# A change to a kernel

A Trainium2 kernel in raw Bass for eight cores. Each change is traced through the code before it is run; then its result is given, and at the end why.

## The inputs

From the reference program:

~~~python
D_MODEL = 1024
BATCH = 16
SEQ = 2048
DEPTH = 1
HEAD_DIM = 64
HEADS_PER_GROUP = 4
ATTN_GROUPS = ((128, 1), (512, 4), (2048, 16))
N_ATTN_HEADS = HEADS_PER_GROUP * len(ATTN_GROUPS)
ATTN_OUT_W = HEADS_PER_GROUP * HEAD_DIM
ROPE_DIM = HEAD_DIM // 4
ROPE_THETA = 500000.0
BLOCK = 128
SSM_CH_PER_GROUP = 16
SSM_GROUPS = 32
SSM_W = SSM_CH_PER_GROUP * SSM_GROUPS
SSM_STATE = 64
D_FF = -(-8 * D_MODEL // (3 * 256)) * 256
QKV_W = 3 * N_ATTN_HEADS * HEAD_DIM
GATE_W = 2 * D_MODEL
IN_W = QKV_W + SSM_W + GATE_W
RMS_EPS = 1e-6
NEG_INF = -1e30
def setup_inputs(seed: int = 0) -> dict:
    key = jax.random.key(seed)
    ks = jax.random.split(key, 24)
    f32 = jnp.float32
    nrm = lambda k, shape, scale: jax.random.normal(k, shape, f32) * scale
    x = jax.random.normal(ks[0], (BATCH, SEQ, D_MODEL), f32)
    norm_mix_g = 1.0 + nrm(ks[1], (DEPTH, D_MODEL), 0.05)
    w_in = nrm(ks[2], (DEPTH, D_MODEL, IN_W), D_MODEL ** -0.5)
    n_idx = jnp.arange(SSM_STATE, dtype=f32)
    ssm_a_re = -0.5 * jnp.exp(nrm(ks[3], (DEPTH, SSM_GROUPS, SSM_STATE), 0.05))
    ssm_a_im = math.pi * n_idx + nrm(ks[4], (DEPTH, SSM_GROUPS, SSM_STATE), 0.01)
    ssm_log_dt = jax.random.uniform(ks[5], (DEPTH, SSM_GROUPS), f32, math.log(1e-3), math.log(1e-1))
    ssm_b_re = nrm(ks[6], (DEPTH, SSM_GROUPS, SSM_STATE, SSM_CH_PER_GROUP), (2.0 * SSM_CH_PER_GROUP) ** -0.5)
    ssm_b_im = nrm(ks[7], (DEPTH, SSM_GROUPS, SSM_STATE, SSM_CH_PER_GROUP), (2.0 * SSM_CH_PER_GROUP) ** -0.5)
    ssm_c_re = nrm(ks[8], (DEPTH, SSM_GROUPS, SSM_CH_PER_GROUP, SSM_STATE), SSM_STATE ** -0.5)
    ssm_c_im = nrm(ks[9], (DEPTH, SSM_GROUPS, SSM_CH_PER_GROUP, SSM_STATE), SSM_STATE ** -0.5)
    ssm_d = nrm(ks[10], (DEPTH, SSM_GROUPS, SSM_CH_PER_GROUP), 1.0)
    w_glu = nrm(ks[11], (DEPTH, SSM_W, 2 * D_MODEL), SSM_W ** -0.5)
    w_attn_out = nrm(ks[12], (DEPTH, ATTN_OUT_W, D_MODEL), ATTN_OUT_W ** -0.5)
    w_out = nrm(ks[13], (DEPTH, D_MODEL, D_MODEL), D_MODEL ** -0.5)
    norm_ffn_g = 1.0 + nrm(ks[14], (DEPTH, D_MODEL), 0.05)
    w_ffn_gate = nrm(ks[15], (DEPTH, D_MODEL, D_FF), D_MODEL ** -0.5)
    w_ffn_up = nrm(ks[16], (DEPTH, D_MODEL, D_FF), D_MODEL ** -0.5)
    w_ffn_down = nrm(ks[17], (DEPTH, D_FF, D_MODEL), D_FF ** -0.5)
    norm_final_g = 1.0 + nrm(ks[18], (D_MODEL,), 0.05)
    return {"x": x, "norm_mix_g": norm_mix_g, "w_in": w_in,
            "ssm_a_re": ssm_a_re, "ssm_a_im": ssm_a_im, "ssm_log_dt": ssm_log_dt,
            "ssm_b_re": ssm_b_re, "ssm_b_im": ssm_b_im, "ssm_c_re": ssm_c_re,
            "ssm_c_im": ssm_c_im, "ssm_d": ssm_d, "w_glu": w_glu,
            "w_attn_out": w_attn_out, "w_out": w_out, "norm_ffn_g": norm_ffn_g,
            "w_ffn_gate": w_ffn_gate, "w_ffn_up": w_ffn_up, "w_ffn_down": w_ffn_down,
            "norm_final_g": norm_final_g}
~~~

## The kernel

This version passes the check below. Parts that the changes do not touch are left out, as marked.

~~~python
import math
from contextlib import ExitStack
import numpy as np
import ml_dtypes
import concourse.bass as bass
import concourse.mybir as mybir
from concourse.bass_utils import run_bass_kernel_spmd
F32 = mybir.dt.float32
BF16 = mybir.dt.bfloat16
AF = mybir.ActivationFunctionType
ALU = mybir.AluOpType
NCORES = 8
S = 2048
D = 1024
NSEQ = 2
# ... lines 16 to 19 left out
L = 16
NJ = L + 1
MAT_W = 5120
MAT_M3, MAT_M4, MAT_A, MAT_B = 1536, 2560, 3584, 4096
BLOCKS = []
# ... lines 25 to 29 left out
NBLK = len(BLOCKS)
# ... lines 31 to 37 left out
def build_program():
    nc = bass.Bass("TRN2", target_bir_lowering=False)
    def din(name, shape, dt=F32):
        return nc.dram_tensor(name, list(shape), dt, kind="ExternalInput").ap()
    x = din("x", [NSEQ * S, D])
    wqkv = din("wqkv", [3, 128, 8 * 768])
# ... lines 44 to 48 left out
    gains = din("gains", [3, D])
    s_lam = din("s_lam", [128, 96])
# ... lines 51 to 58 stand in the diff
    c_ropec = din("c_ropec", [128, 768])
    c_ropes = din("c_ropes", [128, 768])
# ... lines 61 to 64 left out
    ssm_mats = nc.dram_tensor("ssm_mats", [8, 128, MAT_W], BF16).ap()
    ssm_tab = nc.dram_tensor("ssm_tab", [2, 128, 4096], F32).ap()
    with ExitStack() as top:
        top.enter_context(nc.allow_non_contiguous_dma(reason="strided token rows"))
        sg = Signals(nc, top)
        def sb(st, name, shape, dt):
            return st.enter_context(nc.sbuf_tensor(name, list(shape), dt))
        banks = [top.enter_context(nc.psum_tensor(f"bank{i}", [128, 512], F32)) for i in range(8)]
# ... lines 73 to 79 stand in the diff
        ropec = sb(top, "ropec", [128, 768], F32)
        ropes = sb(top, "ropes", [128, 768], F32)
# ... lines 82 to 90 left out
        def at(name, kb, cols, dt=BF16):
            return nc.alloc_sbuf_tensor_at(name, [128, cols], dt, offset=Z0 + int(kb * 1024))
# ... lines 93 to 101 left out
        wqs = [at(f"wg{i}", kb, 8 * 768) for i, kb in enumerate((92, 0))]
# ... lines 103 to 119 left out
        s_bs = at("s_bs", 68, 1024, F32)
        t5 = at("t5", 72, 512, F32)
        t6 = at("t6", 74, 512, F32)
        lam = at("lam", 76.5, 96, F32)
        dts, lrdt, tht, w1, w2, w3, nr, fre, fms = (at(n_, 76.875 + 0.125 * i, 32, F32)
                                                    for i, n_ in enumerate(("dts", "lrdt", "tht", "w1", "w2", "w3", "nr", "fre", "fms")))
# ... lines 126 to 133 stand in the diff
        s_ds = at("s_ds", 138.5, 128, F32)
        E = at("E", 12, 4 * NJ * 16, F32)
# ... lines 136 to 143 left out
        Y = at("Y", 61, 8192)
        U = at("U", 171, 8192)
# ... lines 146 to 178 left out
        CR, CS = s_cs[:, 0:512], s_cs[:, 512:1024]
        B1, B2 = s_bs[:, 0:512], s_bs[:, 512:1024]
# ... lines 181 to 186 stand in the diff
            return ap.rearrange("p (g c) -> p g c", g=32)
        def bc16(ap):
            return ap.unsqueeze(2).to_broadcast([128, 32, 16])
        def powers(t, o, n):
# ... lines 191 to 217 stand in the diff
            e.activation(out=MAG[:], in_=MAG[:], func=AF.Exp)
            e.wait_ge(sg["s_ang"], 1)
            e.activation(out=PI[:], in_=ANG[:], func=AF.Sin, scale=6.2831845)
            e.activation(out=KT[:], in_=ANG[:], func=AF.Abs).then_inc(sg["s_func"], 1)
            e.wait_ge(sg["s_func"], 2)
            e.activation(out=PR[:], in_=KT[:], func=AF.Sin, scale=-6.2831845, bias=HALFPI).then_inc(sg["s_func"], 1)
        done = [0]
        def dve_setup_powers(e):
            def step(ins):
                ins.then_inc(sg["s_step"], 1)
                done[0] += 1
                e.wait_ge(sg["s_step"], done[0])
# ... lines 230 to 242 stand in the diff
            step(e.tensor_tensor(out=w1[:], in0=lr, in1=lr, op=ALU.mult))
            step(e.tensor_tensor(out=w2[:], in0=li, in1=li, op=ALU.mult))
# ... lines 245 to 249 left out
            e.tensor_scalar(out=PRs[:], in0=PR[:], scalar1=SGN1, scalar2=None, op0=ALU.mult).then_inc(sg["s_powers"], 1)
            e.tensor_scalar(out=PIs[:], in0=PI[:], scalar1=SGN, scalar2=None, op0=ALU.mult).then_inc(sg["s_powers"], 1)
# ... lines 252 to 261 left out
        def dve_setup_b(e):
            def step(ins):
# ... lines 264 to 270 stand in the diff
            step(e.tensor_tensor(out=g16(t5[:]), in0=g16(B2), in1=bc16(fre[:]), op=ALU.mult))
            step(e.tensor_tensor(out=g16(t6[:]), in0=g16(B1), in1=bc16(fms[:]), op=ALU.mult))
            step(e.memset(BX[:, 512:528], 0.0))
            e.tensor_tensor(out=BYs[:], in0=t5[:], in1=t6[:], op=ALU.subtract).then_inc(sg["s_powers"], 1)
            e.wait_ge(sg["s_powers"], 3)
        def dve_table_step(e, ch, k):
# ... lines 277 to 283 stand in the diff
                e.wait_ge(sg["s_tstep"], 3 * ch + 1)
                e.tensor_scalar(out=tkk[:], in0=tang[:], scalar1=MAGIC, scalar2=-MAGIC, op0=ALU.add, op1=ALU.add).then_inc(sg["s_tstep"], 1)
            else:
                e.wait_ge(sg["s_tstep"], 3 * ch + 2)
                e.tensor_tensor(out=tang[:], in0=tang[:], in1=tkk[:], op=ALU.subtract).then_inc(sg["s_tstep"], 1)
        def act_tables(e, ch):
            e.wait_ge(sg["s_tstep"], 3 * ch + 3)
            e.activation(out=tkk[:], in_=tang[:], func=AF.Sin, scale=SGN2PI).then_inc(sg["s_tfunc"], 1)
            e.wait_ge(sg["s_tfunc"], 3 * ch + 1)
            e.activation(out=tang[:], in_=tang[:], func=AF.Abs).then_inc(sg["s_tfunc"], 1)
            e.wait_ge(sg["s_tfunc"], 3 * ch + 2)
            e.activation(out=tang[:], in_=tang[:], func=AF.Sin, scale=-6.2831845, bias=HALFPI).then_inc(sg["s_tfunc"], 1)
        def sp_tables(e, ch):
            e.wait_ge(sg["s_tfunc"], 3 * ch + 3)
            e.dma_start(out=ssm_tab[0, :, ch * 2048:(ch + 1) * 2048], in_=tang[:]).then_inc(sg["s_tab_out"], 16)
            e.dma_start(out=ssm_tab[1, :, ch * 2048:(ch + 1) * 2048], in_=tkk[:]).then_inc(sg["s_tab_out"], 16)
        def dve_q_step(e, o, k):
            q4 = tq[:].rearrange("p (g s c) -> p g s c", g=4, s=L)
            r4 = tr[:].rearrange("p (g s c) -> p g s c", g=4, s=L)
            if k == 0:
                if o >= 1:
                    e.wait_ge(sg["s_q"], o)
                e.tensor_tensor(out=q4, in0=chans(BX, o, L), in1=powers(PR, o, L), op=ALU.mult).then_inc(sg["s_qstep"], 1)
            elif k == 1:
                e.tensor_tensor(out=r4, in0=chans(BYs, o, L), in1=powers(PIs, o, L), op=ALU.mult).then_inc(sg["s_qstep"], 1)
            else:
                e.wait_ge(sg["s_qstep"], 2 * o + 2)
                if o >= 1:
                    e.wait_ge(sg["s_mtr"], o)
                e.tensor_tensor(out=Qb[:], in0=tq[:], in1=tr[:], op=ALU.add).then_inc(sg["s_q"], 1)
        def pool_e_step(e, o, k):
            e4 = E[:].rearrange("p (g j c) -> p g j c", g=4, j=NJ)
            t4 = te[:].rearrange("p (g j c) -> p g j c", g=4, j=NJ)
# ... lines 317 to 322 stand in the diff
                e.tensor_tensor(out=e4, in0=chans(CR, o, NJ), in1=powers(PRs, o, NJ), op=ALU.mult).then_inc(sg["s_estep"], 1)
            elif k == 1:
                if o >= 1:
                    e.wait_ge(sg["s_e"], o)
                e.tensor_tensor(out=t4, in0=chans(CS, o, NJ), in1=powers(PI, o, NJ), op=ALU.mult).then_inc(sg["s_estep"], 1)
            else:
                e.wait_ge(sg["s_estep"], 2 * o + 2)
                e.tensor_tensor(out=E[:], in0=E[:], in1=te[:], op=ALU.subtract).then_inc(sg["s_e"], 1)
        def pe_mats_turn(e, o):
            e.wait_ge(sg["s_q"], o + 1)
            if o >= 1:
                e.wait_ge(sg["s_kact"], o)
                e.wait_ge(sg["s_kdve"], o)
# ... lines 336 to 345 left out
        def act_mats_turn(e, o):
# ... lines 347 to 350 left out
            src = bfv(banks[6]).rearrange("p (i c) -> p i c", i=8)
            e.activation(out=m0[:, :, 0:128], in_=src, func=AF.Copy)
            e.activation(out=m0[:, :, 128:192], in_=src[:, :, 0:64], func=AF.Copy).then_inc(sg["s_m01"], 1)
        def act_mats_k(e, o):
# ... lines 355 to 357 left out
            e.activation(out=MOb[o % 2][:].rearrange("p (g n) -> p g n", g=4),
                         in_=E[:].rearrange("p (g n) -> p g n", g=4)[:, :, 16:272], func=AF.Copy).then_inc(sg["s_m3"], 1)
            e.wait_ge(sg["s_k"], o + 1)
            if o == 0:
                e.wait_ge(sg["s_pad_out"], 64)
# ... lines 363 to 369 stand in the diff
            e.wait_ge(sg["s_m01"], o + 1)
# ... lines 371 to 375 left out
            e.wait_ge(sg["s_kdve"], o + 1)
            for gl in range(4):
                e.dma_start(out=kpad[o, gl, :, 240:496], in_=KB[32 * gl:32 * gl + 16, :]).then_inc(sg["s_kpad_out"], 16)
        def sp_mats_toeplitz(e, o):
            e.wait_ge(sg["s_kpad_out"], 64 * (o + 1))
            e.wait_ge(sg["s_pad_out"], 64)
            for s_ in range(16):
                rows = slice((s_ % 8) * 16, (s_ % 8) * 16 + 16)
                if s_ < 8:
                    dst, n, t0 = ssm_mats[o][rows, MAT_A:MAT_B], 128, 8
                else:
# ... lines 387 to 404 stand in the diff
            if n >= 4:
                e.wait_ge(sg["a_normed"], n - 3)
            e.dma_start(out=xst[n % 4][:], in_=x[rows_of(n), :]).then_inc(sg[f"a_x{n % 4}_in"], 16)
        def act_a(e, n):
            e.wait_ge(sg[f"a_x{n % 4}_in"], 16 * (n // 4 + 1))
            if n >= 1:
                e.wait_ge(sg["a_squared"], 2 * n)
            e.activation(out=junk[:], in_=xst[n % 4][:], func=AF.Square, accum_out=ss[n % 2][:, 0:1]).then_inc(sg["a_squared"], 1)
            e.wait_ge(sg["a_squared"], 2 * n + 1)
            if n >= 2:
                e.wait_ge(sg["a_normed"], n - 1)
            e.activation(out=ss[n % 2][:, 0:1], in_=ss[n % 2][:, 0:1], func=AF.Ln, scale=1.0 / D, bias=EPS).then_inc(sg["a_squared"], 1)
            e.wait_ge(sg["a_squared"], 2 * n + 2)
            e.activation(out=rs[n % 2][:, 0:1], in_=ss[n % 2][:, 0:1], func=AF.Exp, scale=-0.5).then_inc(sg["a_root"], 1)
        def dve_a(e, n):
            p = n % 2
            e.wait_ge(sg["a_root"], n + 1)
            if n >= 2:
                e.wait_ge(sg["a_tr"], n - 1)
            e.scalar_tensor_tensor(out=htm[p][:], in0=xst[n % 4][:], scalar=rs[p][:, 0:1], in1=gain0[:], op0=ALU.mult, op1=ALU.mult).then_inc(sg["a_normed"], 1)
        def a_bank(n):
            return banks[7]
        def pe_a(e, n):
            e.wait_ge(sg["a_normed"], n + 1)
# ... lines 429 to 433 left out
        def dve_a_evac(e, n):
            tt = n % 16
            e.wait_ge(sg["a_tr"], n + 1)
# ... lines 437 to 443 stand in the diff
            return ap3.rearrange("p k (n i d) -> p k d n i", d=dil, i=128)[:, :, r_, n_, :]
        def att_rows(q, g, ix):
            gi, dil, r_, n_, blk = BLOCKS[ix]
            return att[g, q * S:(q + 1) * S, :].rearrange("(n i d) c -> d n i c", d=dil, i=128)[r_, n_]
        def heads(ap):
# ... lines 449 to 462 stand in the diff
                if o_ + 1 < 8:
# ... lines 464 to 469 left out
                if o_ % 2 == 1:
                    j_ += 1
                    YT_AT[q_][half_of(j_)] = o_ // 2
        T_TAIL, T_END = 2 * NBLK, 2 * NBLK + 6
        def sp_index(it):
            return it - 2 if it <= 33 else it
        MG_AT = [{sp_index((TG[q_][o - 2] + 3) // 2): o for o in range(2, 8)} for q_ in range(NSEQ)]
        MY_AT = [{sp_index((TY[q_][o - 2] + 2) // 2): o for o in range(2, 8)} for q_ in range(NSEQ)]
        U3 = U[:].rearrange("p (g k m) -> p g k m", g=32, k=2)
        Y4 = Y[:].rearrange("p (s f) -> p s f", s=L)
        YI = Y[:].rearrange("p (g s c) -> p g s c", g=32, s=L)
        Y5 = Y[:].rearrange("p (s g c) -> p s g c", s=L, g=32)
        YF = Y[:].rearrange("p (g k f) -> p g k f", g=32, k=2)
# ... lines 483 to 485 left out
        WU3 = wus[:].rearrange("p (k c) -> p k c", k=8)
# ... lines 487 to 493 stand in the diff
                i = U_AT[q][t]
# ... lines 495 to 497 left out
                if q == 0 and i >= 1:
                    e.wait_ge(sg["c_u"], q * 16 + i)
# ... lines 500 to 519 stand in the diff
                n = q * 8 + o
# ... lines 521 to 529 stand in the diff
                    e.wait_ge(sg["c_gelu"], 2 * (n - 1))
# ... lines 531 to 539 left out
            if t in YO_AT[q]:
# ... lines 541 to 545 left out
                for i in range(2):
# ... lines 547 to 550 left out
                    for gi in range(2):
                        gl = 2 * i + gi
# ... lines 553 to 561 left out
            if t in YT_AT[q]:
                ch = YT_AT[q][t]
                e.wait_ge(sg["c_gelu"], 2 * (q * 8 + 2 * ch + 2))
                for i in range(2):
                    for s_ in range(8):
# ... lines 567 to 581 stand in the diff
                    e.wait_ge(sg["c_y"], q * 16 + o * 2 + i + 1)
# ... lines 583 to 590 stand in the diff
        def dve_c(e, q, t):
# ... lines 592 to 610 left out
            if t - 1 in UT_AT[q]:
                o = UT_AT[q][t - 1]
# ... lines 613 to 619 stand in the diff
                e.wait_ge(sg[f"tabs{o % 2}_in"], 32 * (q * 4 + o // 2 + 1))
# ... lines 621 to 623 left out
                e.tensor_tensor(out=m1[:], in0=bC[0][:, :], in1=tab[o % 2][0][:], op=ALU.mult).then_inc(sg["c_m"], 1)
                e.wait_ge(sg["c_gs"], 2 * n + 2)
                e.tensor_tensor(out=m2[:], in0=bC[1][:, :], in1=tab[o % 2][1][:], op=ALU.mult).then_inc(sg["c_m"], 1)
                e.wait_ge(sg["c_m"], 2 * (n + 1))
                e.tensor_tensor(out=m1[:], in0=m1[:], in1=m2[:], op=ALU.add).then_inc(sg["c_sum"], 1)
            if t - 1 in YT_AT[q]:
                ch = YT_AT[q][t - 1]
                e.wait_ge(sg["c_ytr"], q * 8 + ch * 2 + 1)
                e.tensor_copy(out=YA3[:, ch, :].rearrange("p (m s) -> p m s", s=L)[:, :, 0:8],
                              in_=bfv(bC[0]).rearrange("p (s m) -> p m s", s=8)).then_inc(sg["c_ycopyD"], 1)
        def sp_c_gs(e, q, o):
            n = q * 8 + o
            if q == 0 and o == 0:
                e.wait_ge(sg["s_toep_out"], 8 * 256)
                e.wait_ge(sg["s_mats_out"], 8 * 64)
                e.wait_ge(sg["s_kpad_out"], 8 * 64)
                e.wait_ge(sg["s_tab_out"], 64)
                e.wait_ge(sg["s_e"], 8)
                e.wait_ge(sg["s_q"], 8)
                e.wait_ge(sg["s_mtr"], 8)
            if o >= 2:
                e.wait_ge(sg["c_gs"], 2 * (n - 1))
            e.dma_start(out=matg[o % 2][:], in_=ssm_mats[o][:, 0:MAT_M3]).then_inc(sg[f"matg{o % 2}_in"], 16)
            if o >= 2:
                e.wait_ge(sg["c_p"], 2 * (n - 1))
            for k in range(2):
                e.dma_start(out=tab[o % 2][k][:], in_=ssm_tab[k, :, o * 512:(o + 1) * 512]).then_inc(sg[f"tabs{o % 2}_in"], 16)
        def sp_c_y(e, q, o):
            if o >= 2:
                e.wait_ge(sg["c_y"], 2 * (q * 8 + o - 1))
            e.dma_start(out=maty[o % 2][:], in_=ssm_mats[o][:, MAT_M3:MAT_W]).then_inc(sg[f"maty{o % 2}_in"], 16)
        def sp_c(e, q, ix):
            if ix in MG_AT[q]:
                sp_c_gs(e, q, MG_AT[q][ix])
            if ix in MY_AT[q]:
                sp_c_y(e, q, MY_AT[q][ix])
        def sp_c_first(e, q):
            e.wait_ge(sg["a_normed"], 16 * (q + 1))
            for o in range(2):
                sp_c_gs(e, q, o)
                sp_c_y(e, q, o)
        def pe_b(e, q):
            N0 = q * NBLK
            def proj(ix):
                n = N0 + ix
                W3 = W3s[BLOCKS[ix][0]]
                hblk = tokv(ix, H3)
                e.wait_ge(sg["a_evac"], 16 * q + min(ix + 1, 16))
                e.wait_ge(sg[f"wg{BLOCKS[ix][0]}_in"], 16 * (q + 1))
# ... lines 673 to 679 stand in the diff
                for kc in range(8):
                    ins = e.matmul(bV, lhsT=hblk[:, kc, :], rhs=W3[:, kc, 512:768], start=kc == 0, stop=kc == 7)
                ins.then_inc(sg["b_proj"], 1)
            def transp(ix):
                n = N0 + ix
                e.wait_ge(sg["b_rope"], n + 1)
                if ix >= 1:
                    e.wait_ge(sg["b_qkT"], n)
                    e.wait_ge(sg["b_evac"], N0 + min(ix + 2, NBLK))
# ... lines 689 to 711 left out
            def pt(ix):
                n = N0 + ix
# ... lines 714 to 721 stand in the diff
                        ins = e.transpose(bfv(bPT)[:, c_:c_ + 128], prob[ix % 2][:, c_:c_ + 128], identb[:])
                ins.then_inc(sg["b_pt"], 1)
            def pv(ix):
                n = N0 + ix
                prev = BLOCKS[ix][3] > 0
                e.wait_ge(sg["b_ptcopy"], n + 1)
                if 1 <= ix <= G1:
# ... lines 729 to 734 stand in the diff
                    if prev:
                        e.matmul(dst, lhsT=probT[ix % 2][:, 2 * h * 128:(2 * h + 1) * 128], rhs=vaug[(ix - 1) % 6][:, vs], start=True, stop=False)
                    ins = e.matmul(dst, lhsT=probT[ix % 2][:, (2 * h + 1) * 128:(2 * h + 2) * 128], rhs=vaug[ix % 6][:, vs], start=not prev, stop=True)
                ins.then_inc(sg["b_pv"], 1)
# ... lines 739 to 745 stand in the diff
                    ins = e.transpose(bAT[:, j * 128:(j + 1) * 128], attm[ix % 2][:, j * 128:(j + 1) * 128], identb[:])
                ins.then_inc(sg["b_attr"], 1)
# ... lines 748 to 756 left out
            for ix in range(NBLK):
# ... lines 758 to 763 stand in the diff
                    pe_mats_turn(e, TURN_AT[ix])
# ... lines 765 to 770 left out
                    proj(ix + 3)
# ... lines 772 to 785 stand in the diff
        def act_b(e, q):
            N0 = q * NBLK
# ... lines 788 to 800 stand in the diff
                    e.wait_ge(sg["b_pv"], n - 4)
                e.activation(out=heads(vaug[ix % 6][:])[:, :, 0:64], in_=heads(bV), func=AF.Copy).then_inc(sg["b_evac"], 1)
# ... lines 803 to 819 left out
            def o_copy(ix):
                e.wait_ge(sg["b_pv"], N0 + ix + 1)
                e.activation(out=ob[ix % 4][:, 0:260], in_=bO65, func=AF.Copy).then_inc(sg["b_o"], 1)
            def attn_copy(ix):
                r_ = BLOCKS[ix][2]
                if q == 0 and ix == G2:
                    e.wait_ge(sg["s_mats_out"], 8 * 64)
                e.wait_ge(sg["b_attr"], q * 16 + ix - G2 + 1)
                e.activation(out=AT3.rearrange("p j (i d) -> p j d i", d=16)[:, :, r_, :],
# ... lines 829 to 867 stand in the diff
            def qkcopy(ix):
# ... lines 869 to 873 left out
            def maxima(ix):
# ... lines 875 to 878 left out
                elif ix >= G2 + 4:
                    e.wait_ge(sg["b_attm"], q * 16 + ix - G2 - 3)
                    e.wait_ge(sg["b_mult"], q * 32 + ix - G1 - 3)
                if ix >= G1:
                    e.wait_ge(sg[f"st{ix % 4}_in"], 16 * (8 * q + (ix - G1) // 4 + 1))
# ... lines 884 to 894 left out
            def ptcopy(ix):
# ... lines 896 to 900 left out
                    e.tensor_copy(out=probT[ix % 2][:], in_=bfv(bPT)).then_inc(sg["b_ptcopy"], 1)
                else:
                    e.tensor_copy(out=probT[ix % 2][:].rearrange("p (h two q) -> p h two q", h=4, two=2)[:, :, 1, :],
                                  in_=bfv(bPT).rearrange("p (h two q) -> p h two q", h=4, two=2)[:, :, 1, :]).then_inc(sg["b_ptcopy"], 1)
            def fold(ix):
                k = q * 32 + ix - G1
                e.wait_ge(sg["b_pv"], N0 + ix + 1)
                e.wait_ge(sg["b_mult"], k + 1)
                e.tensor_tensor(out=ob[ix % 4][:, 0:260], in0=bO65, in1=opr[ix % 2][:, 0:260], op=ALU.add).then_inc(sg["b_fold"], 1)
            def divide(ix):
                k = q * 16 + ix - G2
                O3 = heads(ob[ix % 4][:, 0:260])
                e.wait_ge(sg["b_fold"], q * 32 + ix - G1 + 1)
# ... lines 914 to 918 left out
                                op=ALU.mult).then_inc(sg["b_attm"], 1)
# ... lines 920 to 930 stand in the diff
                    fold(ix - 2)
# ... lines 932 to 939 left out
                if q == 0:
                    if ix + 4 < 16:
                        dve_a_evac(e, ix + 4)
# ... lines 943 to 949 stand in the diff
                        dve_table_step(e, *TAB_AT[ix])
# ... lines 951 to 960 left out
        def pool_b(e, q):
            N0 = q * NBLK
            def rope(ix):
                n = N0 + ix
                gi, dil, r_, n_, blk = BLOCKS[ix]
# ... lines 966 to 982 left out
            def carry(ix):
# ... lines 984 to 991 left out
                if ix >= G1 + 2:
                    e.wait_ge(sg["b_fold"], k - 1)
                e.tensor_tensor(out=heads(opr[p][:, 0:260]), in0=heads(st[ix % 4][:, 0:260]),
                                in1=wst[p][:].unsqueeze(2).to_broadcast([128, 4, 65]), op=ALU.mult).then_inc(sg["b_mult"], 1)
# ... lines 996 to 1002 left out
                e.memset(v_[:], 1.0).then_inc(sg["b_vinit"], 1)
# ... lines 1004 to 1011 stand in the diff
                    carry(ix)
# ... lines 1013 to 1021 stand in the diff
                    e.wait_ge(sg["b_proj"], N0 + 16)
                    e.dma_start(out=wqs[0][:], in_=wqkv[2]).then_inc(sg["wg2_in"], 16)
                if q == 0 and ix == 31:
                    e.wait_ge(sg["s_k"], 8)
                    e.wait_ge(sg["s_m3"], 8)
# ... lines 1027 to 1035 stand in the diff
                    e.wait_ge(sg["c_y"], 16 * (q + 1))
                    load_dp(e, 2)
                    load_dp(e, 3)
        def sp_b(e, q):
# ... lines 1040 to 1049 left out
            for ix in range(NBLK):
                if ix < G2:
                    if ix < G1:
                        e.wait_ge(sg["b_o"], q * 16 + ix + 1)
                    else:
                        e.wait_ge(sg["b_fold"], q * 32 + ix - G1 + 1)
                    e.dma_start(out=att_rows(q, BLOCKS[ix][0], ix), in_=ob[ix % 4][:]).then_inc(sg[f"ob{ix % 4}_out"], 16)
                k = ix + 4
                if G1 <= k < NBLK:
                    gi, dil, r_, n_, blk = BLOCKS[k]
                    for j in range(4):
                        e.wait_ge(sg[f"ob{j}_out"], 16 * (8 * q + (n_ + 1 if gi == 1 else 4 + r_ % 4 + 1)))
                    if k >= G1 + 4:
                        e.wait_ge(sg["b_mult"], q * 32 + k - G1 - 3)
                    e.dma_start(out=st[k % 4][:], in_=att_rows(q, gi - 1, k)).then_inc(sg[f"st{k % 4}_in"], 16)
                if q == 0:
# ... lines 1066 to 1072 stand in the diff
            if ix in OUT_AT:
                sp_mats_out(e, OUT_AT[ix])
# ... lines 1075 to 1258 left out
        for k_, what in enumerate(order):
# ... lines 1260 to 1491 left out
def _host_consts():
# ... lines 1493 to 1503 left out
    for gi, (_, dil) in enumerate(GROUPS):
        nb = (S // dil) // 128
        for r_ in range(dil):
            for n_ in range(nb):
# ... lines 1508 to 1510 left out
                rc[:, gi, blk, :] = np.cos(ang)
# ... lines 1512 to 1521 stand in the diff
def _prep_inputs(inputs):
# ... lines 1523 to 1527 left out
    for gi in range(3):
# ... lines 1529 to 1558 left out
        for gl in range(4):
# ... lines 1560 to 1569 left out
    return np.concatenate(outs, axis=0).reshape(16, S, D)
~~~

## The check

Each version is built for the chip and then run in the instruction-level simulator with its race detector on. The run must end, and the outputs must be finite and agree with the reference within bounds. A version can fail by a data race, a semaphore race, a deadlock, NaN or inf, wrong values, a read of memory that it has not written, or a refusal by the build. The simulator fills memory that was never written with NaN and refuses most reads of bytes that still belong to an earlier tile.

## Change 1, to the kernel above

~~~diff
--- before.py
+++ after.py
@@ -51,8 +51,7 @@
     s_b = din("s_b", [128, 2 * 512])
     s_c = din("s_c", [128, 2 * 512])
     s_d = din("s_d", [128, 128])
-    c_jv = din("c_jv", [128, NJ * 32])
-    c_cst = din("c_cst", [128, 8])
+    c_cst = din("c_cst", [128, 8 + NJ])
     c_mrow = din("c_mrow", [128, 128])
     c_ident = din("c_ident", [128, 128], BF16)
     c_smask = din("c_smask", [128, 512], BF16)
@@ -73,7 +72,7 @@
         def bfv(bank):
             return bank[:].bitcast(BF16)
         identb = sb(top, "identb", [128, 128], BF16)
-        cst = sb(top, "cst", [128, 8], F32)
+        cst = sb(top, "cst", [128, 8 + NJ], F32)
         SGN, SGN1, SGN2PI, HALFPI, EPS = (cst[:, i:i + 1] for i in range(5))
         eps = cst[:, 4:5]
         rope_at = -(-nc.sbuf_base // 32) * 32
@@ -126,8 +125,8 @@
         s_cs = at("s_cs", 104, 1024, F32)
         BX = at("BX", 108, 528, F32)
         BYs = at("BYs", 110.125, 512, F32)
-        PR, PI, PRs, PIs, jv, MAG, ANG, KT = (at(n_, 112.25 + 2.125 * i, NJ * 32, F32)
-                                              for i, n_ in enumerate(("PR", "PI", "PRs", "PIs", "jv", "MAG", "ANG", "KT")))
+        PR, PI, PRs, PIs, MAG, ANG, KT = (at(n_, 112.25 + 2.125 * i, NJ * 32, F32)
+                                              for i, n_ in enumerate(("PR", "PI", "PRs", "PIs", "MAG", "ANG", "KT")))
         tq = at("tq", 120.75, 1024, F32)
         tr = at("tr", 124.75, 1024, F32)
         mrow = at("mrow", 138, 128, F32)
@@ -181,6 +180,7 @@
         lr, li, ldt = lam[:, 0:32], lam[:, 32:64], lam[:, 64:96]
         def v3(t):
             return t[:].rearrange("p (j g) -> p j g", j=NJ)
+        jv = cst[:, 8:8 + NJ].unsqueeze(2).to_broadcast([128, NJ, 32])
         def bc_j(t):
             return t[:].unsqueeze(1).to_broadcast([128, NJ, 32])
         def g16(ap):
@@ -191,27 +191,31 @@
             return t[:, 0:n * 32].rearrange("p (j g) -> p g j", g=32)[:, 4 * o:4 * o + 4, :].unsqueeze(3).to_broadcast([128, 4, n, 16])
         def chans(ap, o, n):
             return ap[:, 64 * o:64 * o + 64].rearrange("p (g c) -> p g c", g=4).unsqueeze(2).to_broadcast([128, 4, n, 16])
+        def rope_part(t, gi, n):
+            return t[:, gi * 256:(gi + n) * 256]
         def sp_setup_in(e):
-            for dst, src in ((lam[:], s_lam), (cst[:], c_cst), (jv[:], c_jv)):
+            for dst, src in ((lam[:], s_lam), (cst[:], c_cst)):
                 e.dma_start(out=dst, in_=src).then_inc(sg["s_par_in"], 16)
             sp_a(e, 0)
             e.dma_start(out=identb[:], in_=c_ident).then_inc(sg["ident_in"], 16)
             e.dma_start(out=gain0[:], in_=gains[0:1, :].partition_broadcast(128)).then_inc(sg["ident_in"], 16)
+            e.dma_start(out=s_bs[:], in_=s_b).then_inc(sg["s_b_in"], 16)
             sp_a(e, 1)
             for dst, src in ((ropec, c_ropec), (ropes, c_ropes)):
-                e.dma_start(out=dst[:], in_=src).then_inc(sg["rope_in"], 16)
+                e.dma_start(out=rope_part(dst, 0, 1), in_=rope_part(src, 0, 1)).then_inc(sg["rope_in"], 16)
             sp_a(e, 2)
             sp_a(e, 3)
         def sp_setup_in2(e):
-            e.dma_start(out=s_bs[:], in_=s_b).then_inc(sg["s_bc_in"], 16)
             e.dma_start(out=s_cs[:], in_=s_c).then_inc(sg["s_bc_in"], 16)
             e.dma_start(out=mrow[:], in_=c_mrow).then_inc(sg["s_bc_in"], 16)
             e.dma_start(out=s_ds[:], in_=s_d).then_inc(sg["s_bc_in"], 16)
             e.wait_ge(sg["s_zero"], 1)
             for k in range(4):
                 e.dma_start(out=kpad.rearrange("o g c n -> (o g c) n")[k * 128:(k + 1) * 128, 0:240], in_=KB[:, 0:240]).then_inc(sg["s_pad_out"], 16)
+            for dst, src in ((ropec, c_ropec), (ropes, c_ropes)):
+                e.dma_start(out=rope_part(dst, 1, 2), in_=rope_part(src, 1, 2)).then_inc(sg["rope_in"], 16)
         def act_setup_powers(e):
-            e.wait_ge(sg["s_par_in"], 48)
+            e.wait_ge(sg["s_par_in"], 32)
             e.activation(out=dts[:], in_=ldt, func=AF.Exp).then_inc(sg["s_func"], 1)
             e.wait_ge(sg["s_mag"], 1)
             e.activation(out=r16[:], in_=lrdt[:], func=AF.Exp, scale=16.0)
@@ -230,13 +234,13 @@
             def turns(dst, src, tmp):
                 step(e.tensor_scalar(out=tmp, in0=src, scalar1=MAGIC, scalar2=-MAGIC, op0=ALU.add, op1=ALU.add))
                 return e.tensor_tensor(out=dst, in0=src, in1=tmp, op=ALU.subtract)
-            e.wait_ge(sg["s_par_in"], 48)
+            e.wait_ge(sg["s_par_in"], 32)
             e.wait_ge(sg["s_func"], 1)
             step(e.tensor_tensor(out=lrdt[:], in0=lr, in1=dts[:], op=ALU.mult))
-            e.tensor_tensor(out=v3(MAG), in0=v3(jv), in1=bc_j(lrdt), op=ALU.mult).then_inc(sg["s_mag"], 1)
+            e.tensor_tensor(out=v3(MAG), in0=jv, in1=bc_j(lrdt), op=ALU.mult).then_inc(sg["s_mag"], 1)
             step(e.scalar_tensor_tensor(out=tht[:], in0=li, scalar=1.0 / (2.0 * math.pi), in1=dts[:], op0=ALU.mult, op1=ALU.mult))
             step(turns(tht[:], tht[:], w1[:]))
-            step(e.tensor_tensor(out=v3(ANG), in0=v3(jv), in1=bc_j(tht), op=ALU.mult))
+            step(e.tensor_tensor(out=v3(ANG), in0=jv, in1=bc_j(tht), op=ALU.mult))
             turns(ANG[:], ANG[:], KT[:]).then_inc(sg["s_ang"], 1)
             step(e.tensor_scalar(out=w2[:], in0=tht[:], scalar1=float(L), scalar2=None, op0=ALU.mult))
             step(turns(ph[:], w2[:], w1[:]))
@@ -264,7 +268,7 @@
                 ins.then_inc(sg["s_step"], 1)
                 done[0] += 1
                 e.wait_ge(sg["s_step"], done[0])
-            e.wait_ge(sg["s_bc_in"], 64)
+            e.wait_ge(sg["s_b_in"], 16)
             step(e.tensor_tensor(out=g16(t5[:]), in0=g16(B1), in1=bc16(fre[:]), op=ALU.mult))
             step(e.tensor_tensor(out=g16(t6[:]), in0=g16(B2), in1=bc16(fms[:]), op=ALU.mult))
             step(e.tensor_tensor(out=BX[:, 0:512], in0=t5[:], in1=t6[:], op=ALU.add))
@@ -277,7 +281,10 @@
             gs = slice(ch * 16, ch * 16 + 16)
             tv = tang[:].rearrange("p (g m) -> p g m", g=16)
             if k == 0:
-                e.wait_ge(sg["s_tab_out"], 32 * ch)
+                if ch == 0:
+                    e.wait_ge(sg["s_bc_in"], 48)
+                else:
+                    e.wait_ge(sg["s_tab_out"], 32 * ch)
                 e.tensor_tensor(out=tv, in0=ph[:, gs].unsqueeze(2).to_broadcast([128, 16, 128]),
                                 in1=mrow[:].unsqueeze(1).to_broadcast([128, 16, 128]), op=ALU.mult).then_inc(sg["s_tstep"], 1)
             elif k == 1:
@@ -317,6 +324,7 @@
             if k == 0:
                 if o == 0:
                     e.wait_ge(sg["s_powers"], 3)
+                    e.wait_ge(sg["s_bc_in"], 48)
                 else:
                     e.wait_ge(sg["s_k"], o)
                     e.wait_ge(sg["s_m3"], o)
@@ -363,7 +371,9 @@
             e.activation(out=KB[:, 16:256], in_=banks[6][:, 16:256], func=AF.Copy).then_inc(sg["s_kact"], 1)
         def dve_mats_k(e, o):
             e.wait_ge(sg["s_kact"], o + 1)
-            if o >= 1:
+            if o == 0:
+                e.wait_ge(sg["s_bc_in"], 48)
+            else:
                 e.wait_ge(sg["s_kpad_out"], 64 * o)
             e.tensor_tensor(out=KB[:, 0:16], in0=banks[6][:, 0:16], in1=s_ds[:, o * 16:(o + 1) * 16], op=ALU.add).then_inc(sg["s_kdve"], 1)
         def sp_mats_out(e, o):
@@ -387,18 +397,20 @@
                     dst, n, t0 = ssm_mats[o][rows, MAT_B:MAT_W], 256, 0
                 e.dma_start(out=dst.rearrange("c (g n) -> c g n", g=4),
                             in_=kpad[o, :, :, (t0 + s_) * 16:(t0 + s_) * 16 + n].rearrange("g c n -> c g n")).then_inc(sg["s_toep_out"], 16)
-        def at_iter(first, every, count):
-            return {first + every * o: o for o in range(count)}
-        Q_AT = {3 + 3 * o + k: (o, k) for o in range(8) for k in range(3)}
-        E_AT = {**{4 + 3 * o: (o, (0, 1)) for o in range(8)}, **{5 + 3 * o: (o, (2,)) for o in range(8)}}
-        TURN_AT = at_iter(6, 3, 8)
-        K_AT = at_iter(7, 3, 8)
-        KDVE_AT = at_iter(8, 3, 8)
-        OUT_AT = at_iter(7, 3, 8)
-        TOEP_AT = at_iter(9, 3, 8)
-        TAB_AT = {12: (0, 0), 13: (0, 1), 14: (0, 2), 16: (1, 0), 17: (1, 1), 18: (1, 2)}
-        TFUNC_AT = {15: 0, 19: 1}
-        TOUT_AT = {14: 0, 18: 1}
+        SETUP = (3, 6, 9, 12, 15, 17, 19, 21)
+        Q_AT, E_AT = {}, {}
+        for o_, s_ in enumerate(SETUP):
+            for k_ in range(3):
+                Q_AT.setdefault(s_ + k_, []).append((o_, k_))
+                E_AT.setdefault(s_ + 1 + (k_ == 2), []).append((o_, k_))
+        TURN_AT = {s_ + 3: o_ for o_, s_ in enumerate(SETUP)}
+        K_AT = {s_ + 4: o_ for o_, s_ in enumerate(SETUP)}
+        KDVE_AT = {s_ + 5: o_ for o_, s_ in enumerate(SETUP)}
+        OUT_AT = {s_ + 4: o_ for o_, s_ in enumerate(SETUP)}
+        TOEP_AT = {s_ + 5: o_ for o_, s_ in enumerate(SETUP)}
+        TAB_AT = {12: (0, 0), 13: (0, 1), 14: (0, 2), 20: (1, 0), 22: (1, 1), 24: (1, 2)}
+        TFUNC_AT = {15: 0, 25: 1}
+        TOUT_AT = {14: 0, 24: 1}
         def rows_of(n):
             return slice(n * 128, (n + 1) * 128)
         def sp_a(e, n):
@@ -437,7 +449,7 @@
             e.tensor_copy(out=H3[:, :, tt * 128:(tt + 1) * 128], in_=bfv(a_bank(n)).rearrange("p (k t) -> p k t", k=8)).then_inc(sg["a_evac"], 1)
         bQK, bVT, bS2, bPT, bOB, bC = banks[0], banks[1], [banks[2], banks[3]], banks[4], banks[5], [banks[6], banks[7]]
         bV, bT = bVT[:, 0:256], bfv(bVT)[:, 512:1024]
-        bO65, bAT = bOB[:, 0:260], bfv(bPT)[:, 0:256]
+        bO65, bAT = bOB[:, 0:260], bfv(bOB)[:, 768:1024]
         G1, G2 = 16, 32
         def tokv(ix, ap3):
             gi, dil, r_, n_, blk = BLOCKS[ix]
@@ -449,14 +461,14 @@
             return ap.rearrange("p (h e) -> p h e", h=4)
         def of_par(ap, par):
             return ap.rearrange("p (j par) -> p par j", par=2)[:, par, :]
-        U_AT = [{32 + i: i for i in range(16)}, {8 + i: i for i in range(16)}]
-        UT_AT = [{48 + 2 * o: o for o in range(8)}, {24 + o: o for o in range(8)}]
+        U_AT = [{24 + 2 * i: i for i in range(16)}, {8 + i: i for i in range(16)}]
+        UT_AT = [{56 + o: o for o in range(8)}, {24 + o: o for o in range(8)}]
         GS_AT, YO_AT, YT_AT = [{}, {}], [{}, {}], [{}, {}]
         TG, TY = [{}, {}], [{}, {}]
         for q_ in range(NSEQ):
             j_ = 0
             def half_of(j):
-                return 66 + (8 * j) // 5 if q_ == 0 else 32 + 2 * j
+                return 66 + (8 * j) // 5 if q_ == 0 else 33 + 2 * j
             GS_AT[q_][half_of(0)] = 0
             TG[q_][0] = half_of(0)
             for o_ in range(8):
@@ -487,7 +499,7 @@
         HS = H3.rearrange("p k (i s) -> p k s i", s=L)
         def v4(t):
             return t[:].rearrange("p (g m) -> p g m", g=4)
-        def c_bank(q, i):
+        def u_bank(q, i):
             return bC[1] if q == 0 else bC[i % 2]
         def pe_c(e, q, t):
             if t in U_AT[q]:
@@ -500,20 +512,21 @@
                 if q == 1 and i >= 2:
                     e.wait_ge(sg["c_u"], q * 16 + i - 1)
                 for kc in range(8):
-                    ins = e.matmul(c_bank(q, i)[:, :], lhsT=HS[:, kc, i, :], rhs=WU3[:, kc, :], start=kc == 0, stop=kc == 7)
+                    ins = e.matmul(u_bank(q, i)[:, :], lhsT=HS[:, kc, i, :], rhs=WU3[:, kc, :], start=kc == 0, stop=kc == 7)
                 ins.then_inc(sg["c_uproj"], 1)
             if t in UT_AT[q]:
                 o = UT_AT[q][t]
                 if o == 0:
                     e.wait_ge(sg["c_u"], q * 16 + 16)
-                if q == 0 and o >= 1:
-                    e.wait_ge(sg["c_ucopy"], q * 8 + o)
-                if q == 1 and o >= 2:
+                    if q == 0:
+                        e.wait_ge(sg["s_kact"], 8)
+                        e.wait_ge(sg["s_kdve"], 8)
+                if o >= 2:
                     e.wait_ge(sg["c_ucopy"], q * 8 + o - 1)
                 for gl in range(4):
                     for k in range(2):
                         o_ = (gl * 2 + k) * 128
-                        ins = e.transpose(bfv(c_bank(q, o))[:, o_:o_ + 128], YF[:, o * 4 + gl, k, :], identb[:])
+                        ins = e.transpose(bfv(bC[o % 2])[:, o_:o_ + 128], YF[:, o * 4 + gl, k, :], identb[:])
                 ins.then_inc(sg["c_utr"], 1)
             if t in GS_AT[q]:
                 o = GS_AT[q][t]
@@ -521,9 +534,6 @@
                 e.wait_ge(sg[f"matg{o % 2}_in"], 16 * (q * 4 + o // 2 + 1))
                 if o == 0:
                     e.wait_ge(sg["c_ucopy"], q * 8 + 8)
-                    if q == 0:
-                        e.wait_ge(sg["s_kact"], 8)
-                        e.wait_ge(sg["s_kdve"], 8)
                 elif o == 1:
                     e.wait_ge(sg["c_m"], 2 * n)
                 elif o % 2 == 0:
@@ -567,15 +577,15 @@
                         ins = e.transpose(bfv(bC[i])[:, s_ * 128:(s_ + 1) * 128], Y4[:, i * 8 + s_, ch * 128:(ch + 1) * 128], identb[:])
                     ins.then_inc(sg["c_ytr"], 1)
         def act_c(e, q, t):
-            if t - 1 in U_AT[q]:
-                i = U_AT[q][t - 1]
+            if t in U_AT[q]:
+                i = U_AT[q][t]
                 if q == 1 and i == 0:
                     for k in range(4):
                         e.wait_ge(sg[f"d_x1{k}_out"], 16 * 4)
                 e.wait_ge(sg["c_uproj"], q * 16 + i + 1)
-                e.activation(out=YI[:, :, L - 1 - i, :], in_=c_bank(q, i)[:, :].rearrange("p (g c) -> p g c", g=32), func=AF.Copy).then_inc(sg["c_u"], 1)
-            if t - 1 in YO_AT[q]:
-                o = YO_AT[q][t - 1]
+                e.activation(out=YI[:, :, L - 1 - i, :], in_=u_bank(q, i)[:, :].rearrange("p (g c) -> p g c", g=32), func=AF.Copy).then_inc(sg["c_u"], 1)
+            if t in YO_AT[q]:
+                o = YO_AT[q][t]
                 if o == 0:
                     e.wait_ge(sg["c_utr"], q * 8 + 8)
                 for i in range(2):
@@ -583,8 +593,8 @@
                     g0 = o * 4 + 2 * i
                     e.activation(out=Y5[:, :, g0:g0 + 2, :].rearrange("p s g c -> p g s c"),
                                  in_=bC[i][:, :].rearrange("p (g s c) -> p g s c", g=2, s=L), func=AF.Gelu).then_inc(sg["c_gelu"], 1)
-            if t - 1 in YT_AT[q]:
-                ch = YT_AT[q][t - 1]
+            if t in YT_AT[q]:
+                ch = YT_AT[q][t]
                 e.wait_ge(sg["c_ytr"], q * 8 + ch * 2 + 2)
                 e.activation(out=YA3[:, ch, :].rearrange("p (m s) -> p m s", s=L)[:, :, 8:16],
                              in_=bfv(bC[1]).rearrange("p (s m) -> p m s", s=8), func=AF.Copy).then_inc(sg["c_ycopyA"], 1)
@@ -613,7 +623,7 @@
                 if q == 0 and o == 0:
                     e.wait_ge(sg["s_tab_out"], 64)
                 e.wait_ge(sg["c_utr"], q * 8 + o + 1)
-                e.tensor_copy(out=U[:, o * 1024:(o + 1) * 1024], in_=bfv(c_bank(q, o))[:, :]).then_inc(sg["c_ucopy"], 1)
+                e.tensor_copy(out=U[:, o * 1024:(o + 1) * 1024], in_=bfv(bC[o % 2])[:, :]).then_inc(sg["c_ucopy"], 1)
             if t - 1 in GS_AT[q]:
                 o = GS_AT[q][t - 1]
                 n = q * 8 + o
@@ -673,7 +683,8 @@
                 if ix >= 1:
                     e.wait_ge(sg["b_qk"], n)
                 for kc in range(8):
-                    e.matmul(bQK[:, :], lhsT=hblk[:, kc, :], rhs=W3[:, kc, 0:512], start=kc == 0, stop=kc == 7)
+                    ins = e.matmul(bQK[:, :], lhsT=hblk[:, kc, :], rhs=W3[:, kc, 0:512], start=kc == 0, stop=kc == 7)
+                ins.then_inc(sg["b_pqk"], 1)
                 if ix >= 1:
                     e.wait_ge(sg["b_evac"], n)
                     e.wait_ge(sg["b_qkT"], N0 + max(ix - 1, 1))
@@ -714,8 +725,6 @@
                 e.wait_ge(sg["b_exp"], 2 * n + 2)
                 if ix >= 1:
                     e.wait_ge(sg["b_ptcopy"], n)
-                if ix >= G2 + 3:
-                    e.wait_ge(sg["b_attn"], q * 16 + ix - G2 - 2)
                 for h in range(4):
                     for half in ((0, 1) if BLOCKS[ix][3] > 0 else (1,)):
                         c_ = (2 * h + half) * 128
@@ -729,6 +738,8 @@
                     e.wait_ge(sg["b_o"], q * 16 + ix)
                 elif ix > G1:
                     e.wait_ge(sg["b_fold"], q * 32 + ix - G1)
+                if ix >= G2 + 2:
+                    e.wait_ge(sg["b_attn"], q * 16 + ix - G2 - 1)
                 for h in range(4):
                     dst = bO65[:, h * 65:(h + 1) * 65]
                     vs = slice(h * 65, (h + 1) * 65)
@@ -739,7 +750,7 @@
             def attn_tr(ix):
                 k = q * 16 + ix - G2
                 e.wait_ge(sg["b_attm"], k + 1)
-                e.wait_ge(sg["b_ptcopy"], N0 + min(ix + 3, NBLK))
+                e.wait_ge(sg["b_fold"], q * 32 + min(ix + 2, NBLK) - G1)
                 if ix > G2:
                     e.wait_ge(sg["b_attn"], k)
                 for j in range(2):
@@ -758,6 +769,8 @@
                 scores(ix)
                 if ix + 1 < NBLK:
                     transp(ix + 1)
+                if ix - 3 >= G2:
+                    attn_tr(ix - 3)
                 if q == 0 and ix + 4 < 16:
                     pe_a(e, ix + 4)
                 if q == 0 and ix in TURN_AT:
@@ -772,14 +785,12 @@
                 pe_c(e, q, 2 * ix + 1)
                 if ix >= 1:
                     pv(ix - 1)
-                if ix - 3 >= G2:
-                    attn_tr(ix - 3)
+            attn_tr(NBLK - 3)
             pt(NBLK - 1)
             pe_c(e, q, T_TAIL)
             pv(NBLK - 1)
-            attn_tr(NBLK - 3)
+            pe_c(e, q, T_TAIL + 1)
             attn_tr(NBLK - 2)
-            pe_c(e, q, T_TAIL + 1)
             attn_tr(NBLK - 1)
             for t in range(T_TAIL + 2, T_END):
                 pe_c(e, q, t)
@@ -788,13 +799,14 @@
             def evac(ix):
                 n = N0 + ix
                 k = ix % 3
-                e.wait_ge(sg["b_proj"], n + 1)
+                e.wait_ge(sg["b_pqk"], n + 1)
                 if ix >= 3:
                     e.wait_ge(sg["b_tr"], n - 2)
                     e.wait_ge(sg["b_rope"], n - 2)
                 e.activation(out=q8[k][:].rearrange("p (h e) -> p h e", h=8),
                              in_=bQK[:, :].rearrange("p (h e) -> p h e", h=8)[:, :, 0:16], func=AF.Copy)
                 e.activation(out=qktm[k][:], in_=bQK[:, :], func=AF.Copy).then_inc(sg["b_qk"], 1)
+                e.wait_ge(sg["b_proj"], n + 1)
                 if ix < 6:
                     e.wait_ge(sg["b_vinit"], 6 * q + ix + 1)
                 else:
@@ -829,39 +841,41 @@
                              in_=bAT.rearrange("p (j i) -> p j i", j=2), func=AF.Copy).then_inc(sg["b_attn"], 1)
             if q == 0:
                 act_setup_powers(e)
-                for t in range(6):
+                for t in range(4):
                     act_a(e, t)
             for k_ in range(3):
                 evac(k_)
+                if q == 0:
+                    act_a(e, k_ + 4)
             for ix in range(NBLK):
                 if 0 <= ix - 2 < G1:
                     o_copy(ix - 2)
-                if ix - 4 >= G2:
-                    attn_copy(ix - 4)
                 softmax(ix)
                 if ix >= G1:
                     weight(ix)
+                if ix - 3 >= G2:
+                    attn_copy(ix - 3)
+                if ix >= 1:
+                    act_c(e, q, 2 * ix - 1)
                 act_c(e, q, 2 * ix)
                 if ix + 3 < NBLK:
                     evac(ix + 3)
                 if q == 0:
-                    if ix + 6 < 16:
-                        act_a(e, ix + 6)
+                    if ix + 7 < 16:
+                        act_a(e, ix + 7)
                     if ix in TURN_AT:
                         act_mats_turn(e, TURN_AT[ix])
                     if ix in K_AT:
                         act_mats_k(e, K_AT[ix])
                     if ix in TFUNC_AT:
                         act_tables(e, TFUNC_AT[ix])
-                act_c(e, q, 2 * ix + 1)
-            attn_copy(NBLK - 4)
+            attn_copy(NBLK - 3)
+            act_c(e, q, T_TAIL - 1)
             act_c(e, q, T_TAIL)
             act_c(e, q, T_TAIL + 1)
-            attn_copy(NBLK - 3)
             attn_copy(NBLK - 2)
-            act_c(e, q, T_TAIL + 2)
             attn_copy(NBLK - 1)
-            for t in range(T_TAIL + 3, T_END):
+            for t in range(T_TAIL + 2, T_END):
                 act_c(e, q, t)
         def dve_b(e, q):
             N0 = q * NBLK
@@ -920,11 +934,13 @@
             if q == 0:
                 dve_setup_powers(e)
                 e.wait_ge(sg["ident_in"], 32)
-                for t in range(5):
+                dve_setup_b(e)
+                for t in range(4):
                     dve_a(e, t)
                     if 1 <= t:
                         dve_a_evac(e, t - 1)
-                dve_setup_b(e)
+                dve_a_evac(e, 3)
+                dve_a(e, 4)
             qkcopy(0)
             for ix in range(NBLK):
                 if ix - 2 >= G1:
@@ -943,7 +959,8 @@
                     if ix + 5 < 16:
                         dve_a(e, ix + 5)
                     if ix in Q_AT:
-                        dve_q_step(e, *Q_AT[ix])
+                        for o, k in Q_AT[ix]:
+                            dve_q_step(e, o, k)
                     if ix in KDVE_AT:
                         dve_mats_k(e, KDVE_AT[ix])
                     if ix in TAB_AT:
@@ -1004,8 +1021,6 @@
             if q == 1:
                 no_state()
             if q == 0:
-                e.wait_ge(sg["a_normed"], 4)
-                e.dma_start(out=wqs[1][:], in_=wqkv[1]).then_inc(sg["wg1_in"], 16)
                 e.wait_ge(sg["rope_in"], 32)
             for ix in range(-3, NBLK):
                 if ix >= G1:
@@ -1013,9 +1028,13 @@
                 if ix + 3 < NBLK:
                     rope(ix + 3)
                 if q == 0 and ix in E_AT:
-                    for k in E_AT[ix][1]:
-                        pool_e_step(e, E_AT[ix][0], k)
-                if q == 0 and ix == 12:
+                    for o, k in E_AT[ix]:
+                        pool_e_step(e, o, k)
+                if q == 0 and ix == 1:
+                    e.wait_ge(sg["rope_in"], 64)
+                    e.wait_ge(sg["a_normed"], 8)
+                    e.dma_start(out=wqs[1][:], in_=wqkv[1]).then_inc(sg["wg1_in"], 16)
+                if q == 0 and ix == 10:
                     e.wait_ge(sg["a_normed"], 16)
                     e.dma_start(out=wus[:], in_=wu).then_inc(sg["wu_in"], 16)
                 if ix == 14:
@@ -1027,9 +1046,9 @@
                     e.wait_ge(sg["s_e"], 8)
                     no_state()
                     e.wait_ge(sg["s_q"], 8)
-                if ix == 31:
+                if ix == 36 - 5 * q:
                     load_dp(e, 0)
-                if ix == 33:
+                if ix == 40 - 7 * q:
                     e.wait_ge(sg["b_proj"], N0 + 32)
                     load_dp(e, 1)
                 if q == 1 and ix == 38:
@@ -1066,7 +1085,7 @@
                     if ix + 11 < 16:
                         sp_a(e, ix + 11)
                     sp_setup_out(e, ix)
-                    if ix == 30:
+                    if ix == 27:
                         sp_c_first(e, q)
                 sp_c(e, q, ix)
         def sp_setup_out(e, ix):
@@ -1512,10 +1531,10 @@
                 rs[:, gi, blk, :] = np.sin(ang)
     c["c_ropec"] = np.concatenate([rc, rc], axis=3).reshape(128, 768)
     c["c_ropes"] = np.concatenate([-rs, rs], axis=3).reshape(128, 768)
-    c["c_jv"] = np.broadcast_to(np.repeat(np.arange(NJ, dtype=np.float32), 32)[None, :], (128, NJ * 32)).copy()
     c["c_mrow"] = np.broadcast_to(np.arange(128, dtype=np.float32)[None, :], (128, 128)).copy()
     sgn = np.where(np.arange(128) < 64, 1.0, -1.0).astype(np.float32)
-    cst = np.zeros((128, 8), np.float32)
+    cst = np.zeros((128, 8 + NJ), np.float32)
+    cst[:, 8:] = np.arange(NJ, dtype=np.float32)[None, :]
     cst[:, 0], cst[:, 1], cst[:, 2], cst[:, 3], cst[:, 4] = -sgn, sgn, sgn * np.float32(6.2831845), math.pi / 2, 1e-6
     c["c_cst"] = cst
     return c
~~~

### Trace

1. The hunks, in order.
 - `c_jv` goes, and `cst` grows to 8 + NJ columns. The setup tiles MAG, ANG and KT move down 2.125 KiB.
 - `jv` becomes a broadcast view of `cst`.
 - The `s_b` load moves into `sp_setup_in` under `s_b_in`. The rope tables load in two parts on one semaphore `rope_in`. `s_par_in` is 32 and `s_bc_in` is 48.
 - New `s_bc_in` waits appear in the table, E and KDVE steps.
 - The setup schedule becomes `SETUP`, with lists in Q_AT and E_AT.
 - `bAT` moves from bank 4 to bank 5. `U_AT`, `UT_AT` and `half_of` change. UT alternates banks 6 and 7 for q = 0.
 - `act_c` handles t, not t - 1.
 - `b_pqk` splits the projection signal. `pv`, `attn_tr` and `pt` change waits, and `attn_tr`/`attn_copy` change place.
 - The ACT and DVE prologues change. The Pool loads of wg1, wu and dp move. `sp_c_first` moves to ix 27. The host constants follow.

2. Is `jv` legal and written? The view is [128, 17, 32] with a zero inner step, the second input is `bc_j`, and the output is `v3(MAG)`. All are SBUF. The host writes `cst[:, 8:] = np.arange(NJ...)`, the old `c_jv` values. DVE waits `s_par_in` 32, which is the full count of the two DMAs. This closes.

3. Do the moved tiles collide? MAG is 120.75–122.875, ANG 122.875–125 and KT 125–127.125, while tq is 120.75–124.75 and tr 124.75–128.75. tq and tr are first written by Q step (0, 0) and (0, 1) at ix 3 and 4 on DVE. The last printed ACT reader of KT is the Sin that increments `s_func`, and PRs and PIs are formed by DVE from its result before the loop. MAG's last use is unprinted, in DVE's setup. The old layout had the same tq/tr overlap with jv, MAG, ANG and KT. No new party appears.

4. s_bs is 68–72 KiB, and Y is 61–77 KiB. U copies now write Y from t = 24, ix 12. Can setup still read s_bs, t5 or t6? `dve_setup_b` ends in `s_powers` 3, and Pool's E step 0 waits for 3. ACT's K step 0 at ix 7 reads E for MOb, so ACT at ix 12 appears to be behind it. The exact wait in lines 355–357 is left out.

5. Counts on `s_bc_in`: three DMAs remain (s_cs, mrow, s_ds), 48 in total, and every wait asks for 48. `s_b_in` has one DMA, and its wait asks for 16. Both waits need the full total, so no partial mix can meet them.

6. Counts on `rope_in`: `sp_setup_in` issues two DMAs (part 0 of ropec and ropes, +16 each). `sp_setup_in2` issues two more (parts 1–2), 64 in total. Pool runs `e.wait_ge(sg["rope_in"], 32)` before its loop and then reads part 0 in `rope(0)`. The second wait, 64 at ix 1, is full. Can the wait for 32 be met by other increments? The Trainium skill's DMA page says that completion is not FIFO per issuing engine, and that two DMAs in flight on one semaphore can let a partial-total wait pass early. So the first ropec DMA plus one later DMA could give 32 while ropes part 0 is still landing.

7. Does anything hold the later two DMAs until Pool has passed 32? `sp_setup_in2` has one wait, `s_zero` ≥ 1, and no wait on `rope_in`. The call site is left out and unchanged, but the old code bounds it. Old DVE ran `dve_a` 0 to 4, then `dve_setup_b`, which waited for `s_bc_in` 64 from `sp_setup_in2`, and only later `dve_a(5)`. Thus SP had to issue those DMAs with `a_normed` at most 5. `sp_a(9)` waits for `a_normed` 6, so the call stands before `sp_a(9)`.

8. Does `a_normed` 5 imply Pool's passage? The new DVE prologue reaches `dve_a(4)` before `qkcopy(0)`. Its waits are `a_root` (ACT) and `a_tr` (PE); ACT's `act_a(4)` follows `evac(0)`, which needs `b_pqk` and `b_proj` only. For ix below 3 it does not wait for `b_rope`. No printed path leads from Pool's rope wait to `a_normed` 5.

9. Could `s_zero` be that path? Its increment is not printed. Pool's prologue from `no_state()` through the wait for 32 and the outer loop are printed without it. A KB clear in earlier setup would come before the wait and order nothing. On the printed lines the increments to 64 are unordered with the wait for 32.

10. The schedule. SETUP is 3, 6, 9, 12, 15, 17, 19, 21. At ix 17, DVE runs (4, 2), making `s_q` 5, then (5, 0), which waits for 5: in order. (5, 2) at 19 waits for `s_mtr` 5, from the PE turn at 18. Pool's E (5, 0) at 18 waits for `s_m3` 5, from ACT at 19; Pool has already issued rope(21) and carry(18), so ACT can arrive. OUT(5) is 21 and TOEP(4) is 20, so the 64·(o + 1) kpad waits stay ahead of the next batch. The last turn, K and KDVE are 24, 25 and 26, and TOEP is 26, before `sp_c_first` at 27. `sp_tables(1)` at 24 waits for ACT's ix 25, whose state loads through block 28 are already issued. This closes.

11. Bank 5: `attn_tr(ix - 3)` at iteration ix waits for folds through block ix - 2, the last `pv` issued. For ix = 40, block 37 waits for fold 38, and `pv(39)` then waits for `b_attn` 6, blocks 32 to 37. At the tail, `attn_tr(45)` waits for fold 46, `pv(47)` for copy 45, and `attn_tr(46)` for fold 47. PE, ACT and DVE take turns. The transpose clears bank bits only between finished `pv` groups.

12. Banks 6 and 7: for q = 0, UT starts at t = 56 with `c_u` 16, `s_kact` 8 and `s_kdve` 8. From o = 2 it waits for the copy two earlier. U at 24 + 2i waits for `c_u` i, copied in the preceding iteration. At i = 0, HS reads all tokens, before `proj(15)` waits for `a_evac` 16; lines 495–497, which would hold that wait, are left out. The point stays open.

13. Prologue: DVE evacuates tile 3 before `dve_a(4)`, and ACT reaches `act_a(6)` needing `a_normed` 5, which `dve_a(4)` gives. Pool at ix 1 waits for `a_normed` 8, from DVE ix 2; rope(4) is already issued. At ix 10 it waits for 16, from DVE ix 10; rope(13) is already issued. No cycle appears.

14. `b_pqk`: ACT reads bank 0 after the eighth QK matmul's increment, while PE writes bank 1. The V copy still waits for `b_proj`. This closes.

15. Weighing: steps 6 to 9 leave one ambiguous wait. Pool's `rope_in` ≥ 32 can be met by the later pair, since nothing printed orders that pair after it. It is met early, before the first rope, and the ordering is missing on every schedule. The residual doubt is the unprinted `s_zero` producer and whether two DMAs of one SP queue are judged unordered. Other places close or, as with lines 495–497, cannot be judged. The forecast is a semaphore race on `rope_in`.

Verdict before the run: it fails with a semaphore race (chance of passing: 30 in 100).

### Result

The version failed with a semaphore race.

~~~text
SemaphoreRace: SP (I-1512) increments semaphore 103:rope_in from 32 to 48 and is not ordered after Pool (I-228)'s wait for it >= 32, which can be met by SP (I-1497) (incremented it to 16), SP (I-1498) (incremented it to 32) and also by SP (I-1498) (incremented it to 32) and this update: on hardware the wait may pass after either.
~~~

## Trying a fix

Steps 6 to 9 found it: SP's I-1512, taking semaphore 103, `rope_in`, from 32 to 48, is the later pair's first load; I-1497 and I-1498 are the first pair; Pool's I-228 waits for 32. The later pair needs its own semaphore, awaited in full.

~~~diff
--- before.py
+++ after.py
@@ -214,5 +214,5 @@
                 e.dma_start(out=kpad.rearrange("o g c n -> (o g c) n")[k * 128:(k + 1) * 128, 0:240], in_=KB[:, 0:240]).then_inc(sg["s_pad_out"], 16)
             for dst, src in ((ropec, c_ropec), (ropes, c_ropes)):
-                e.dma_start(out=rope_part(dst, 1, 2), in_=rope_part(src, 1, 2)).then_inc(sg["rope_in"], 16)
+                e.dma_start(out=rope_part(dst, 1, 2), in_=rope_part(src, 1, 2)).then_inc(sg["rope2_in"], 16)
         def act_setup_powers(e):
             e.wait_ge(sg["s_par_in"], 32)
@@ -1032,5 +1032,5 @@
                         pool_e_step(e, o, k)
                 if q == 0 and ix == 1:
-                    e.wait_ge(sg["rope_in"], 64)
+                    e.wait_ge(sg["rope2_in"], 32)
                     e.wait_ge(sg["a_normed"], 8)
                     e.dma_start(out=wqs[1][:], in_=wqkv[1]).then_inc(sg["wg1_in"], 16)
~~~

`rope_in` now ends at 32 and `rope2_in` at 32, so each Pool wait asks for a full total. Parts 1 and 2 are awaited at ix 1, before `rope(16)` at ix 13. The cost is one more semaphore, likely made by name as `s_b_in` was. The first fault may have hidden another, chiefly in the earlier U projection and the left-out waits of banks 6 and 7; passing is still the likelier end. Chance of passing: 66 in 100.

The patched version deadlocked.

~~~text
DeadlockException: Deadlock detected!
simulate(): machine quiescent with 5 timeline(s) still parked — deadlock:
  Core 0: ACT waits for PL, PL waits for ACT.
  Core 0: ACT is stuck at I-18062 (EventSemaphore, just before kernel.py:831): b_dm (Sem121) is 3 and must be >= 4. PL I-446 (TensorTensor, kernel.py:1007) would add 1, but comes 7 instructions after I-439, where PL is stuck; 60 more instructions would add to it.
  Core 0: PL is stuck at I-439 (EventSemaphore, just before kernel.py:331): s_m3 (Sem115) is 4 and must be >= 5. ACT I-18077 (Activation, kernel.py:366) would add 1, but comes 15 instructions after I-18062, where ACT is stuck; 3 more instructions would add to it.
[cut]
~~~

### A second try, on top of the first

The first fault is gone; one that it hid now shows, and step 10 had passed it. At ix 19 ACT runs `weight(19)` before `act_mats_k(4)` and waits for `b_dm` 4, likely from Pool's `carry(19)`. Pool stands at ix 18 in E step (5, 0), waiting for `s_m3` 5, which `act_mats_k(4)` would give; only `carry(18)` is issued. The change's `SETUP` steps of 2 put E (o, 0) at s + 1 before K (o - 1); turns 6 and 7 repeat it. They also put PE's turn and the `s_kdve` increment that it awaits in one iteration. The message is cut after Pool's line. E must start no earlier than the previous K, and KDVE one iteration before the next turn. Steps of 3 give both; starting at 0 keeps the end at 21.

~~~diff
--- before.py
+++ after.py
@@ -398,5 +398,5 @@
                 e.dma_start(out=dst.rearrange("c (g n) -> c g n", g=4),
                             in_=kpad[o, :, :, (t0 + s_) * 16:(t0 + s_) * 16 + n].rearrange("g c n -> c g n")).then_inc(sg["s_toep_out"], 16)
-        SETUP = (3, 6, 9, 12, 15, 17, 19, 21)
+        SETUP = (0, 3, 6, 9, 12, 15, 18, 21)
         Q_AT, E_AT = {}, {}
         for o_, s_ in enumerate(SETUP):
~~~

E (o, 0) now stands at 3o + 1, the iteration of K (o - 1), after its carry. KDVE (o - 1) at 3o + 2 precedes the turn at 3o + 3. The last K, KDVE and TOEP stay at 25, 26 and 26, before `sp_c_first` at 27. New risks are the first turn at 3 beside the token phase, Pool waiting for `s_bc_in` at ix 1, and left-out waits; a further hidden fault in the U steps remains possible. Chance of passing: 62 in 100.

The patched version passed the check.

The run confirms both repairs together; it was not run on a chip. `rope2_in` cures the race: each Pool wait asks for a full total. The new `SETUP` cures the deadlock and gives up the steps of 2 in the last setup turns, starting three iterations earlier instead. That KDVE must stand one iteration before the next turn is a guess at left-out DVE lines, which no run tested alone; so was `carry(19)` as the source of `b_dm` 4.

## Why change 1 failed

The deciding rule of the first fault is in the message, and the Trainium skill's DMA page agrees: only a DMA's full 16 says that its data landed, and two DMAs in flight on one semaphore can fill each other's count. The kernel before the change was protected because only two whole-table DMAs used `rope_in`, so 32 was its final total.

The second fault has another rule: engines run their queues in order, so a wait placed in one engine's iteration must not need work that the other engine does only after something this engine issues behind that wait, here in its next iteration. The spacing of 3 protected the old kernel: each E step 0 stood in the iteration of the previous K.

A chip could be harmed by the race: Pool's `rope` could read table bytes still stale. The page measured stale reads of this kind; this kernel's is not run.

The trace in hindsight. The forecast was right for the first run. Step 6 decided it; steps 7 to 9 argued the missing order. Step 6 imagined `ropes` late; the message names the other pairing, with the first load absent.

Step 10 is false in its "so ACT can arrive" and "This closes": ACT at ix 19 needed a Pool increment that comes after the E step, and `carry(18)` was not enough. Step 15 is false in counting it among the places that close. The race hid this deadlock.

Step 8 is false in saying `evac(0)` "needs `b_pqk` and `b_proj` only": it also waits for `b_vinit` 1, from a Pool memset whose line stands before the rope wait, so the conclusion survives. Step 3 is false in forming PIs from the Sin that reads KT: that Sin writes PR, and PIs is made from PI, which the Sin of ANG writes. Step 12 is false in saying that HS "reads all tokens": `HS[:, kc, i, :]` takes every sixteenth token, though from all 16 tiles, so the need for `a_evac` 16 stands.

Steps 7 and 9 rested on left-out lines, the call of `sp_setup_in2` and the producer of `s_zero`; the message settles that neither gave the order. Steps 3, 4, 10 and 12 also leaned on left-out lines. The patches leave the U steps of step 12 as they were, and the patched version passed, so the check found no fault there.

To carry over. When a load is split into stages on one semaphore, check every wait for less than the final total: a later DMA that is ordered neither after that wait nor after the increments that the wait counts can meet it early. Give such a stage its own semaphore, or order its DMAs. When a schedule is compressed, check each pair of engines for waits in both directions, with the order inside each iteration.
